# A change to a kernel

A Trainium2 kernel in raw Bass. Each change is traced through the code before it is run; then its result is given, and at the end why.

## The inputs

From the reference program:

~~~python
D_MODEL = 4096
BATCH = 1
SEQ = 256
DEPTH = 2
HEAD_DIM = 128
GRID_W = 64
Q_BLOCK = 128
NORM_EPS = 1e-6
NEG_INF = -1e30
A_HEADS = 16
A_KV_HEADS = 4
ROPE_THETA = 10000.0
B_HEADS = 16
NA_ROWS_MAX = 8
NA_COLS = 16
C_HEADS = 32
C_KV_HEADS = 8
C_WINDOW = 128
A_Q = A_HEADS * HEAD_DIM
A_KV = A_KV_HEADS * HEAD_DIM
B_W = B_HEADS * HEAD_DIM
AB_WIDTH = A_Q + B_W
AB_IN = A_Q + 2 * A_KV + 3 * B_W + AB_WIDTH
C_Q = C_HEADS * HEAD_DIM
C_KV = C_KV_HEADS * HEAD_DIM
C_IN = C_Q + 2 * C_KV + C_Q
N_EVEN = (DEPTH + 1) // 2
N_ODD = DEPTH // 2
kernel_name = "hybrid_gqa_natten_swa_gated_encoder"
_drawn_inputs = setup_inputs
def setup_inputs(seed: int = 0) -> dict:
    key = jax.random.key(seed)
    ks = jax.random.split(key, 12)
    f32 = jnp.float32
    x = jax.random.normal(ks[0], (BATCH, SEQ, D_MODEL), f32)
    norm_w = 1.0 + 0.02 * jax.random.normal(ks[1], (DEPTH, D_MODEL), f32)
    w_in_ab = jax.random.normal(ks[2], (N_EVEN, D_MODEL, AB_IN), f32) * D_MODEL ** -0.5
    w_out_ab = jax.random.normal(ks[3], (N_EVEN, AB_WIDTH, D_MODEL), f32) * AB_WIDTH ** -0.5
    q_norm_a = 1.0 + 0.02 * jax.random.normal(ks[4], (N_EVEN, HEAD_DIM), f32)
    k_norm_a = 1.0 + 0.02 * jax.random.normal(ks[5], (N_EVEN, HEAD_DIM), f32)
    rpb_b = 0.1 * jax.random.normal(ks[6], (N_EVEN, B_HEADS, 2 * NA_ROWS_MAX - 1, 2 * NA_COLS - 1), f32)
    w_in_c = jax.random.normal(ks[7], (N_ODD, D_MODEL, C_IN), f32) * D_MODEL ** -0.5
    w_out_c = jax.random.normal(ks[8], (N_ODD, C_Q, D_MODEL), f32) * C_Q ** -0.5
    sink_c = 0.5 * jax.random.normal(ks[9], (N_ODD, C_HEADS), f32)
    final_norm_w = 1.0 + 0.02 * jax.random.normal(ks[10], (D_MODEL,), f32)
    return {"x": x, "norm_w": norm_w, "w_in_ab": w_in_ab, "w_out_ab": w_out_ab,
            "q_norm_a": q_norm_a, "k_norm_a": k_norm_a, "rpb_b": rpb_b,
            "w_in_c": w_in_c, "w_out_c": w_out_c, "sink_c": sink_c,
            "final_norm_w": final_norm_w}
def setup_inputs(seed=0):
    import zlib
    import numpy as np
    out = dict(_drawn_inputs(seed))
    spreads = {}
    factors = {'norm_w': 8.0,
     'q_norm_a': 8.0,
     'k_norm_a': 8.0,
     'rpb_b': 7.11,
     'sink_c': 5.417,
     'final_norm_w': 2.852}
    for name, (base, spread) in spreads.items():
        noise = np.random.default_rng([zlib.crc32(name.encode()), seed]).standard_normal(out[name].shape)
        drawn = base * np.exp(spread * noise) if base else spread * noise
        out[name] = __import__('jax').numpy.asarray(drawn.astype(out[name].dtype))
    for name, factor in factors.items():
        out[name] = (out[name] * factor).astype(out[name].dtype)
    return out
~~~

## The kernel

This version passes the check below. Parts that the changes do not touch are left out, as marked.

~~~python
from contextlib import ExitStack
import numpy as np
import concourse.bass as bass
from concourse import mybir
ALU = mybir.AluOpType
ACT = mybir.ActivationFunctionType
AX_X = mybir.AxisListType.X
F32 = mybir.dt.float32
F32R = mybir.dt.float32r
P = 128
SEQ = 256
TT = SEQ // P
DM = 4096
KC = DM // P
HD = 128
GRP = 512
HB = GRP // HD
# ... lines 18 to 23 left out
A_HEADS, A_KV_HEADS, B_HEADS, C_HEADS, C_KV_HEADS = 16, 4, 16, 32, 8
# ... lines 25 to 29 left out
B_Q = A_V + A_KV_HEADS * HD
B_K = B_Q + B_HEADS * HD
B_V = B_K + B_HEADS * HD
AB_GATE = B_V + B_HEADS * HD
# ... lines 34 to 37 left out
NB = KC
LATE = 2
EARLY = KC // 2 - LATE
BLOCKS = ([(0, c) for c in range(EARLY)] + [(1, c) for c in range(EARLY)]
          + [(0, EARLY + c) for c in range(LATE)] + [(1, EARLY + c) for c in range(LATE)])
IN_TURN = [(g, c) for g in range(2) for c in range(KC // 2)]
STARTING = ([(g, c) for c in range(4) for g in range(2)] + [(g, c) for g in range(2) for c in range(4, EARLY)]
            + [(g, EARLY + c) for g in range(2) for c in range(LATE)])
RING = 4
# ... lines 47 to 69 stand in the diff
SQUARES_AT = range(14, 30, 2)
TABLES_AT = range(18, 26)
SPINS = 9
QB = 32
NQ = P // QB
# ... lines 75 to 81 stand in the diff
HEAD_STEP = 1
HEAD_GAP = 6
BIAS_AT = range(4, 28, HEAD_GAP)
TO_PROBS, TO_TURN, TO_FETCH, TO_HI, TO_PT, TO_PV, TO_Y, TO_REST = 1, 2, 4, 6, 7, 7, 8, 9
OUT_PIECES = ((0, GRP), (GRP, 2 * GRP), (2 * GRP, 4 * GRP), (4 * GRP, 6 * GRP), (6 * GRP, DM))
END = NB - RING
# ... lines 88 to 91 left out
class Pair:
    def __init__(self, w, cols, out, side, before, batch=None, x_batch=None, v=None, quads=None,
                 heads=0, heads_step=0, combine=(), spare=None):
        self.w, self.cols, self.out, self.side, self.before = w, cols, out, side, before
        self.batch0, self.x_batch0, self.v0 = batch, x_batch, v
        self.turns = BOTH_TURNS if side in ("qk", "h") else ()
        if side in ("k_norm", "k"):
            self.turns += (K_NORM_TURN if side == "k_norm" else K_TURN,)
        if out == "qg":
            self.turns += (A_TURN if w == "in_ab" else C_TURN,)
        self.x_uses = len(self.turns)
        self.second_uses = sum(turn[0] for turn in self.turns)
        self.blocks = IN_TURN if out in ("qg", "vg") else STARTING if before is None else BLOCKS
        self.quads, self.combine, self.spare = {}, combine, spare or out
# ... lines 106 to 111 stand in the diff
            start = next((q for q in self.quads if q <= b < q + QUAD), None)
            self.op.append(op)
            self.ring_op.append(op if start is None else op + 2 * (b - start))
            if start is None:
                self.freed.append(op + 1)
                op += 1
            else:
# ... lines 119 to 128 stand in the diff
                return k, q, b - q
        return None
    def at(self, i):
        self.i = i
        self.n = self.n0 + self.n_step * i
        self.o = self.o0 + self.o_step * i
        self.quad_n = self.quad0 + self.quad_step * i
        self.folds = self.folds0 + self.folds_step * i
        self.pair_w = self.pair_w0 + self.pair_w_step * i
        self.heads = self.heads0 + self.heads_step * i
# ... lines 139 to 146 left out
def plan():
    g = GRP
    out_cols = lambda p0: ((2 * g * p0, 2 * g), (2 * g * p0 + g, 2 * g))
    a = lambda j: ((A_Q + g * j, g), (AB_GATE + g * j, g))
    qk = lambda j: ((B_Q + g * j, g), (B_K + g * j, g))
    vg = lambda j: ((B_V + g * j, g), (AB_GATE + A_HEADS * HD + g * j, g))
    c = lambda j: ((C_Q + g * j, g), (C_GATE + g * j, g))
    kvc = lambda j: ((C_K + g * j, g), (C_V + g * j, g))
    loops = [
        (1, [Pair("in_ab", ((A_K, 0), (A_V, 0)), "kv", "none", None)]),
# ... lines 157 to 185 stand in the diff
        for k, p in enumerate(pairs):
            p.n0, p.n_step, p.x00, p.x_step = n + k, len(pairs), at_x, x_step
            p.last = False
            p.o0, p.o_step = at_op, sum(q.op[NB] for q in pairs)
            p.quad0, p.quad_step = at_quad, sum(len(q.quads) for q in pairs)
            p.folds0, p.folds_step = at_fold, sum(FOLDS for q in pairs if q.quads)
            at_op += p.op[NB]
# ... lines 193 to 198 stand in the diff
            p.second00, p.second_step = at_second, second_step
            at_second += p.second_uses
        n += rounds * len(pairs)
        ops += rounds * pairs[0].o_step
        quads += rounds * pairs[0].quad_step
        folds += rounds * pairs[0].folds_step
        x += rounds * x_step
        second += rounds * second_step
# ... lines 207 to 249 left out
def build(nc, x, x_cols, w_in_ab, w_out_ab, w_in_c, w_out_c, norm_cols, q_norm, k_norm, final_w, bias_b, sinks,
# ... lines 251 to 258 left out
    with ExitStack() as ctx:
# ... lines 260 to 263 left out
        def place(name, shape, dt, at=None):
            size = int(np.prod(shape[1:])) * 4
            where = top[0] if at is None else at
            if at is None:
                top[0] += (size + 31) // 32 * 32
                assert top[0] <= base + arena_bytes - 32, (name, top[0] - base)
            return nc.alloc_sbuf_tensor_at(name, shape, dt, offset=where), where
        h_hi, h_at = place("h_hi", [P, KC, SEQ], F32R)
        h_lo, h_lo_at = place("h_lo", [P, KC, SEQ], F32R)
        y_hi, y_at = place("y_hi", [P, KC, SEQ], F32R)
        y_lo, y_lo_at = place("y_lo", [P, KC, SEQ], F32R)
        raw, _ = place("raw", [P, RING, 2, GRP], F32)
        w_hi, _ = place("w_hi", [P, RING, 2, GRP], F32R)
        w_lo, _ = place("w_lo", [P, RING, 2, GRP], F32R)
        za, _ = place("za", [P, TT, GRP], F32)
        zb, _ = place("zb", [P, TT, GRP], F32)
# ... lines 280 to 285 left out
        pick_hi, _ = place("pick_hi", [P, TT, HD], F32R)
        pick_lo, _ = place("pick_lo", [P, TT, HD], F32R)
# ... lines 288 to 292 left out
        norm_w, _ = place("norm_w", [P, 2, KC], F32)
        sink, _ = place("sink", [P, C_HEADS], F32)
        neg_sink, _ = place("neg_sink", [P, C_HEADS], F32)
        slope, _ = place("slope", [P, C_HEADS], F32)
        sq_cols, _ = place("sq_cols", [P, TT, 8], F32)
        sq_sum, _ = place("sq_sum", [P, TT], F32)
        sq_part, _ = place("sq_part", [P, TT], F32)
        var, _ = place("var", [P, TT * HB], F32)
        minus_half, _ = place("minus_half", [P, TT * HB], F32)
        rms, _ = place("rms", [P, TT], F32)
        head_rms, _ = place("head_rms", [P, TT * HB], F32)
        head_sum, _ = place("head_sum", [P, TT * HB], F32)
        q_scale, _ = place("q_scale", [P, TT * HB], F32)
        neg_max, _ = place("neg_max", [P, TT], F32)
        exp_bias, _ = place("exp_bias", [P, TT], F32)
        sums, _ = place("sums", [P, TT], F32)
        sink_term, _ = place("sink_term", [P, TT], F32)
        total, _ = place("total", [P, TT], F32)
        inv_sum, _ = place("inv_sum", [P, TT], F32)
        warm, _ = place("warm", [P, 1], F32)
        xT, _ = place("xT", [P, KC, SEQ], F32, at=y_at)
        x_in, _ = place("x_in", [P, TT, DM], F32, at=y_at + KC * SEQ * 4)
        spin, _ = place("spin", [P, GRP], F32R, at=p_at)
        x_fin, _ = place("x_fin", [P, TT, DM], F32, at=h_at)
        fin_w, _ = place("fin_w", [P, DM], F32, at=h_at + TT * DM * 4)
        swap, _ = place("swap", [P, TT, GRP], F32, at=q_at)
        head_stage, _ = place("head_stage", [P, NQ, HEAD_X, QB], F32, at=headT_at)
        head_land, _ = place("head_land", [P, NQ, HEAD_X, QB], F32, at=land_at)
        landing, _ = place("landing", [P, NQ, TURN_X, QB], F32, at=headT_at)
        q_stage, _ = place("q_stage", [P, NQ, TURN_X, QB], F32, at=q_at)
        k_stage, _ = place("k_stage", [P, NQ, TURN_X, QB], F32, at=k_at)
        h_stage, _ = place("h_stage", [P, NQ, TURN_X, QB], F32, at=k_lo_at)
        rope_swap, _ = place("rope_swap", [P, TT, GRP], F32, at=y_at + (KC - HB) * SEQ * 4)
        y, _ = place("y", [P, SEQ], F32, at=t_at + 2 * TT * HD * 4)
        norm_bc, _ = place("norm_bc", [P, 2, HD], F32, at=p_at)
        row = lambda at, k: at + k * SEQ * 4
# ... lines 329 to 331 left out
        last = KC - 4
        sums_of = {
# ... lines 334 to 336 left out
            "x2": mixes("sum_x2", (row(h_lo_at, last), row(h_lo_at, last - 4)),
                        (row(h_lo_at, last - 8), row(h_lo_at, last - 12))),
        }
        spares = lambda name, *ats: tuple(
            tuple(place(f"{name}{k}_{part}", [P, 2, GRP], F32R, at=at)[0] for part, at in zip(("hi", "lo"), pair))
            for k, pair in enumerate(ats))
        spare_of = {
            "vg": spares("spare_ab", (v_at, v_lo_at), (row(y_at, last - 4), row(y_lo_at, last - 4))),
            "x1": spares("spare_x1", (v_at, v_lo_at), (row(h_at, last - 8), row(h_lo_at, last - 8))),
            "x1_end": spares("spare_end", (v_at, v_lo_at), (row(h_at, last - 4), row(h_lo_at, last - 4))),
            "qg": spares("spare_c", (row(y_at, last - 12), row(y_lo_at, last - 12)),
# ... lines 348 to 353 stand in the diff
        mix_t, _ = place("mix_t", [P, 2, GRP], F32, at=p_at)
        mix_of = {"vg": (za, zb), "qg": (mix_q, zb), "x1": (mix_q, mix_t), "x2": (mix_q, mix_t)}
        bias, _ = place("bias", [P, TT, SEQ], F32, at=t_at)
        dist, _ = place("dist", [P, TT, SEQ], F32, at=t_at)
        cos_q, sin_q, cos_k, sin_k = (table[:, k] for k in range(4))
        proj = [[ctx.enter_context(nc.psum_tensor(f"proj{g}{t}", [P, GRP], F32)) for t in range(TT)]
                for g in range(2)]
        sc_ps = ctx.enter_context(nc.psum_tensor("sc_ps", [P, TT, SEQ], F32))
# ... lines 362 to 368 stand in the diff
        q_of = lambda tile, i, t: tile[:, t * HB + i]
        def k_of(tile, kv):
            heads = tile[:].rearrange("p (t h) n -> p t h n", t=TT)
            return heads[:, :, kv] if isinstance(kv, int) else \
                heads[:, :, bass.ds(kv, 1)].rearrange("p t a n -> p t (a n)")
        def sem(name):
            return ctx.enter_context(nc.semaphore(name))
        x_loaded = [sem(f"x_loaded{k}") for k in range(DM // GRP)]
# ... lines 377 to 383 left out
        res_loaded = [sem("res_loaded0"), sem("res_loaded1")]
# ... lines 385 to 389 left out
        block_done = sem("block_done")
        last_tile = sem("last_tile")
        drained = [sem("drained0"), sem("drained1")]
# ... lines 393 to 402 left out
        m1_copied = sem("m1_copied")
        folded = sem("folded")
# ... lines 405 to 418 left out
        probs_ready = sem("probs_ready")
# ... lines 420 to 440 left out
        def turn_tiles(p, k):
            if p.side == "h":
                return (za, zb)[k], (k_stage, h_stage)[k], None, None
# ... lines 444 to 452 stand in the diff
                return w_hi[:, slot], w_lo[:, slot]
            return [tile[:] for tile in spare_of[p.spare][r // 2 % 2]]
        def scratch_of(p):
            parts, sums = (za, zb) if p.out in ("vg", "qg") else (parts_v, sums_v)
# ... lines 457 to 460 left out
        def _(sp):
# ... lines 462 to 464 left out
            def load_xT(k):
                first, last_k = XT_PIECES[k]
                sp.dma_start(xT[:, first:last_k], x_cols[:, first:last_k]).then_inc(xT_loaded[k], 16)
# ... lines 468 to 483 left out
            def load_bias(p, i):
                head = (p.batch - 4) * HB + i
                sp.wait_ge(maxima, maxima_after("B", p.batch * HB + i - 1))
# ... lines 487 to 495 left out
            def put_head(p, i):
                sp.wait_ge(head_turned, p.batch * HB + i + 1)
# ... lines 498 to 501 left out
            def body(p):
                w = weights[p.w]
                for b, (g, c) in enumerate(p.blocks):
                    if b >= RING and p.quad_at(b - RING) is not None and p.quad_at(b - RING)[2] < 3:
                        k, _, part = p.quad_at(b - RING)
                        sp.wait_ge(mixed, QUAD * (p.quad_n + k) + part + 1)
# ... lines 508 to 536 left out
                    if p.side == "h" and p.batch0 is None:
                        if b in (8, 10):
                            k = (b - 8) // 2
                            sp.wait_ge(drained[k], 2 * p.n)
                            first = (p.x_batch0 + p.i) * 2 * GRP + k * GRP
# ... lines 542 to 553 left out
                    if p.n0 == X1_FIRST and b in (10, 30):
# ... lines 555 to 559 left out
                        sp.dma_start((za, zb)[k][:], x_rows[:, :, k * GRP:(k + 1) * GRP]).then_inc(res_loaded[k], 16)
# ... lines 561 to 563 left out
                    if p.out == "x2" and b in FIN_AT:
                        k = FIN_AT.index(b)
                        if p.n0 == X2_FIRST and k == 0:
                            sp.wait_ge(block_done, p.o)
# ... lines 568 to 597 left out
        def _(act):
# ... lines 599 to 601 left out
            def split_hi_first():
                for j in range(2):
# ... lines 604 to 607 left out
                    nc.scalar.activation(w_hi[:, 0, j], raw[:, 0, j], ACT.Copy).then_inc((half_w_hi, hi_ready)[j], 1)
                for j in range(2):
                    act.wait_ge(half_loaded[2 + j], 16)
                    nc.scalar.activation(w_hi[:, 1, j], raw[:, 1, j], ACT.Copy).then_inc((half_w_hi, hi_ready)[j], 1)
# ... lines 612 to 619 left out
            def raw_landed(p, m):
                slot = m % RING
                act.wait_ge(raw_loaded[slot], 16 * (p.n * (NB // RING) + m // RING + (slot > 1)))
            def split_hi_at(p, b):
# ... lines 624 to 627 left out
                slot = m % RING
# ... lines 629 to 631 left out
                if not (isinstance(n, int) and n < RING):
                    act.wait_ge(block_done, slot_free_after(p, m))
                raw_landed(p, m)
                nc.scalar.activation(w_hi[:, slot], raw[:, m % RING], ACT.Copy).then_inc(hi_ready, 1)
                act.wait_ge(hi_ready, n + 1)
            def quad_hi(p, k, start, part):
# ... lines 638 to 641 left out
                def hi(r, source, count=1):
                    if r % 2 == 0:
                        act.wait_ge(block_done, slot_free_after(p, start + r // 2))
                    elif r == 5:
                        act.wait_ge(block_done, n + 2)
                    elif earlier is not None:
                        act.wait_ge(block_done, earlier + (6 if r == 1 else 4))
                    elif r == 1:
                        act.wait_ge(block_done, p.o)
                        act.wait_ge(folded, p.folds)
                        act.wait_ge(sums_split, p.combined + (1 if p.combine else 0))
                    dst, _ = weights_of(p, start, r)
                    nc.scalar.activation(dst, source, ACT.Copy).then_inc(hi_ready, count)
# ... lines 655 to 665 left out
                if part == 3:
# ... lines 667 to 669 left out
                    hi(5, mix[:])
                    act.wait_ge(mixed, mixes_done + 4)
                    hi(6, b21, 2)
            def copy_m1(p, b):
# ... lines 674 to 680 stand in the diff
                        hi, _ = sums_of[stage][quad]
                        act.wait_ge(sums_made, 4 * (p.combined + k + 1))
                        _, sums = scratch_of(p)
                        nc.scalar.activation(hi[:], sums, ACT.Copy).then_inc(sums_hi, 1)
# ... lines 685 to 691 stand in the diff
                        nc.scalar.activation(v_hi[:, t], src[:], ACT.Copy, scale=scale).then_inc(v_hi_ready, 1)
                    elif g == 1 and out in ("qg", "vg"):
                        nc.scalar.activation(zb[:, t], src[:], ACT.Silu, scale=scale).then_inc(drained[g], 1)
                    else:
                        nc.scalar.activation((za, zb)[g][:, t], src[:], ACT.Copy, scale=scale).then_inc(drained[g], 1)
            act.wait_ge(minus_half_set, 1)
            nc.scalar.activation(warm[:], minus_half[:, 0:1], ACT.Copy)
            act.wait_ge(norm_loaded, 16)
            split_hi_first()
            def body(p):
                for b in range(NB):
# ... lines 703 to 720 left out
                    if b == 0 and p.before not in (None, "x1", "x2"):
                        drain(p, 1, p.before)
# ... lines 723 to 739 left out
            def attend(p, b):
                i = head_at(p, b, TO_PROBS)
                if i is not None:
# ... lines 743 to 750 left out
                    last.then_inc(probs_ready, 1)
                if head_at(p, b, TO_PROBS) == 0 and p.side in ("A", "C"):
                    act.wait_ge(drained[1], 2 * p.n)
                    if p.batch0 > 0:
                        act.wait_ge(pv_done, p.batch * HB)
                    cols = bass.ds(kv_head(p) * HD, HD)
                    nc.scalar.activation(pick_hi[:], v_hi[:, :, cols].bitcast(F32), ACT.Copy).then_inc(v_picked, 1)
                    nc.scalar.activation(pick_lo[:], v_lo[:, :, cols].bitcast(F32), ACT.Copy).then_inc(v_picked, 1)
# ... lines 759 to 771 left out
                if i is not None:
                    h = p.batch * HB + i
                    row = (p.batch - (8 if p.side == "C" else 0)) * HB + i
# ... lines 775 to 786 left out
        def _(dve):
            def split_lo(p, b):
# ... lines 789 to 792 left out
                slot = m % RING
# ... lines 794 to 800 left out
            def quad_lo(p, k, start, part):
# ... lines 802 to 806 left out
                def lo(r, source, count=1):
                    hi, dst = weights_of(p, start, r)
                    dve.wait_ge(hi_ready, n + r + 1)
                    minus(dst, source, hi.bitcast(F32)).then_inc(lo_ready, count)
                if part == 0:
                    lo(0, b11)
                if part == 1:
                    second = (start + 1) % RING
                    dve.wait_ge(raw_loaded[second], 16 * (p.n * (NB // RING) + (start + 1) // RING + (second > 1)))
# ... lines 816 to 835 left out
            def make_sums(p, b):
                for k, (at, stage, quad, c1) in enumerate(p.combine):
# ... lines 838 to 847 left out
                    a_hi, a_lo = (y_hi, y_lo) if p.w in ("out_ab", "out_c") else (h_hi, h_lo)
                    dve.wait_ge(block_done, p.o)
# ... lines 850 to 859 left out
                    nc.vector.tensor_tensor(s1, a21, a22, ALU.add).then_inc(sums_made, 1)
                    dve.wait_ge(sums_made, done + 2)
                    nc.vector.tensor_tensor(s2, s1, a11, ALU.subtract).then_inc(sums_made, 1)
                    dve.wait_ge(sums_made, done + 3)
                    nc.vector.tensor_tensor(s4, a12, s2, ALU.subtract).then_inc(sums_made, 1)
# ... lines 865 to 887 stand in the diff
                for j in range(2):
                    k = 2 * m + j
                    last = nc.vector.scalar_tensor_tensor(h_lo[:, k], xT[:, k], norm_w[:, 0, k:k + 1],
# ... lines 891 to 913 left out
            def first_squares(b):
# ... lines 915 to 922 left out
                if b == SQUARES_AT[-1] + 1:
                    dve.wait_ge(squared, 8)
                    nc.vector.tensor_reduce(sq_sum[:], sq_cols[:], AX_X, ALU.add).then_inc(squared, 1)
                    dve.wait_ge(squared, 9)
                    nc.vector.tensor_scalar(var[:, 0:TT], sq_sum[:], 1.0 / DM, EPS, ALU.mult, ALU.add).then_inc(var_ready, 1)
# ... lines 928 to 940 left out
            def rope(p, part, for_k):
# ... lines 942 to 944 left out
                heads = za[:].rearrange("p t (h d) -> p (t h) d", d=HD)
                if part == 0:
# ... lines 947 to 951 left out
                    nc.vector.tensor_tensor(rope_swap[:], za[:], za[:], ALU.mult).then_inc(roped, 1)
                if part == 1:
                    dve.wait_ge(roped, s + 1)
                    nc.vector.tensor_reduce(head_sum[:], rope_swap[:].rearrange("p t (h d) -> p (t h) d", d=HD), AX_X,
                                            ALU.add).then_inc(roped, 1)
                    dve.wait_ge(roped, s + 2)
                    nc.vector.tensor_scalar(var[:], head_sum[:], 1.0 / HD, EPS, ALU.mult, ALU.add).then_inc(var_ready, 1)
# ... lines 959 to 973 left out
                if part == 4:
                    dve.wait_ge(roped, s + 7)
                    nc.vector.tensor_tensor(za[:], za[:], rope_swap[:], ALU.add).then_inc(roped, 1)
# ... lines 977 to 983 left out
            def attend(p, b):
                i = head_at(p, b, TO_PROBS)
                if i is not None:
# ... lines 987 to 989 left out
                    if p.side == "B":
                        dve.wait_ge(bias_loaded, 16 * ((p.batch - 4) * HB + i + 1))
# ... lines 992 to 994 left out
                    if p.side == "C":
                        nc.vector.scalar_tensor_tensor(sc_ps[:], dist[:], slope[:, bass.ds(h - 32, 1)], sc_ps[:],
                                                       ALU.mult, ALU.add).then_inc(maxima, 1)
                        dve.wait_ge(maxima, m + 1)
                    dst = exp_bias if p.side == "B" else neg_max
                    nc.vector.tensor_reduce(dst[:], sc_ps[:], AX_X, ALU.max, negate=True).then_inc(maxima, 1)
# ... lines 1001 to 1023 left out
                if i is not None:
                    h = p.batch * HB + i
                    dve.wait_ge(probs_ready, h + 1)
                    if p.side == "C":
                        nc.vector.tensor_tensor(total[:], sums[:], sink_term[:], ALU.add).then_inc(inverses, 1)
                        dve.wait_ge(inverses, inverses_after("C", h) - 1)
                    nc.vector.reciprocal(inv_sum[:], (total if p.side == "C" else sums)[:]).then_inc(inverses, 1)
# ... lines 1031 to 1042 left out
            def finish_y(p, b):
                i = head_at(p, b, TO_REST)
                if i is not None:
                    h = p.batch * HB + i
                    row = (p.batch - (8 if p.side == "C" else 0)) * HB + i
# ... lines 1048 to 1051 left out
            def turn(p, k):
# ... lines 1053 to 1055 left out
                elif p.side == "A":
                    dve.wait_ge(roped, ROPE_STEPS * (p.batch + 3))
# ... lines 1058 to 1080 left out
            def add_x1(p, g, n):
                dve.wait_ge(block_done, p.o + p.op[p.done0] if g == 0 else p.o)
                dve.wait_ge(res_loaded[g], 16 * (n - X1_FIRST + 1))
                for t in range(TT):
                    z = (za, zb)[g]
                    nc.vector.tensor_tensor(z[:, t], proj[g][t][:], z[:, t], ALU.add).then_inc(drained[g], 1)
            def square_x1(p, g):
# ... lines 1088 to 1096 left out
                nc.vector.tensor_tensor(sq_sum[:], sq_sum[:], sq_part[:], ALU.add).then_inc(summed, 1)
            def add_x2(p, g, n, groups):
                s = 4 * (2 * (n - X2_FIRST) + g)
                first = groups * GRP
                cols = bass.ds(first, GRP)
                dve.wait_ge(block_done, p.o + p.op[p.done0] if g == 0 else p.o)
                if not isinstance(s, int) or s:
                    dve.wait_ge(x2_steps, s)
                for t in range(TT):
                    nc.vector.tensor_tensor(za[:, t], proj[g][t][:], x_fin[:, t, cols], ALU.add).then_inc(drained[g], 1)
# ... lines 1107 to 1112 left out
                nc.vector.tensor_tensor(sq_sum[:], sq_sum[:], sq_part[:], ALU.add).then_inc(x2_steps, 1)
                for t in range(TT):
                    nc.vector.tensor_tensor(x_fin[:, t, cols], za[:, t], fin_w[:, cols], ALU.mult).then_inc(x2_steps, 1)
            def body(p):
                for b in range(NB):
# ... lines 1118 to 1123 left out
                    if p.side in ("A", "B", "C"):
                        finish_y(p, b)
                        if p.side == "C" and p.batch0 == 8 and b == 0:
                            dve.wait_ge(dist_loaded, 16)
                        attend(p, b)
                    if p.n0 == 0 and b + AHEAD < NB and p.blocks[b + AHEAD][0] == 0:
# ... lines 1130 to 1137 stand in the diff
                        drain_v(p, 1, p.n - 1)
                    if b == p.done0 and p.out == "vg":
                        drain_v(p, 0, p.n)
                    if b == 0 and p.before == "x1":
                        add_x1(p, 1, p.n - 1)
                    if b == 0 and p.before == "x2":
                        add_x2(p, 1, p.n - 1, (p.n - 1 - X2_FIRST) * 2 + 1)
                    if b == p.done0 and p.out == "x1":
# ... lines 1146 to 1161 left out
            for t in range(TT):
                one = slice(t, t + 1)
                for g in range(2):
# ... lines 1165 to 1169 left out
                    nc.vector.tensor_tensor_reduce(swap[:, g], za[:, g], za[:, g], 1.0, 0.0, ALU.mult, ALU.add,
                                                   sq_part[:, one]).then_inc(end_squared, 1)
# ... lines 1172 to 1180 left out
                nc.vector.tensor_tensor(x_fin[:, t, cols], za[:, 1], fin_w[:, cols], ALU.mult).then_inc(x2_steps, 1)
# ... lines 1182 to 1188 left out
        def _(pe):
            def three_passes(dst, hi, lo, r_hi, r_lo, start, stop, more=False):
                nc.tensor.matmul(dst, hi, r_hi, start=start, stop=False, skip_group_check=more)
                nc.tensor.matmul(dst, hi, r_lo, start=False, stop=False, skip_group_check=more)
                return nc.tensor.matmul(dst, lo, r_hi, start=False, stop=stop, skip_group_check=more)
# ... lines 1194 to 1196 left out
            def first_blocks(g):
                for j in range(2):
# ... lines 1199 to 1206 left out
                    for dst, toks in tiles:
                        nc.tensor.matmul(dst, h_lo[:, j, toks], w_hi[:, g, j], start=False, stop=False)
                    pe.wait_ge((half_w_lo, lo_ready)[j], g + 1)
                    for dst, toks in tiles:
                        last = nc.tensor.matmul(dst, h_hi[:, j, toks], w_lo[:, g, j], start=False, stop=False)
                last.then_inc(block_done, 1)
            def product(p, b):
                g, c = p.blocks[b]
# ... lines 1215 to 1224 stand in the diff
                    pe.wait_ge(x_split, H_FIRST_X + c // 2 + 1)
                if p.n0 in (X1_FIRST, X2_FIRST) and g == 0:
                    first = 0 if p.n0 == X1_FIRST else 32
                    pe.wait_ge(y_split, first + 2 * c + 2)
                for j, t in [(j, t) for j in range(2) for t in range(TT)]:
                    if (j, t) == (1, 0) and p.side in ("A", "B", "C"):
                        values(p, b)
# ... lines 1232 to 1239 stand in the diff
                c1, c2 = p.quads[start]
                hi, lo = (y_hi, y_lo) if p.w in ("out_ab", "out_c") else (h_hi, h_lo)
                s_hi, s_lo = sums_of[p.out][k]
                (x11, x21), (x12, x22) = proj
                opens, closes = k == 0, start == p.last_quad
                of_tile = lambda c, t: [[tile[:, 2 * c + j, t * P:(t + 1) * P] for tile in (hi, lo)] for j in range(2)]
                of_sum = lambda r: [[tile[:, r, j] for tile in (s_hi, s_lo)] for j in range(2)]
                def times(r, left, dst, first, final, count=1):
# ... lines 1248 to 1271 stand in the diff
                    toks = slice(t * P, (t + 1) * P)
                    for b in range(END, NB):
                        g, c = p.blocks[b]
                        if t == 0:
                            pe.wait_ge(lo_ready, p.o + p.op[b] + 1)
                        for j in range(2):
                            k = 2 * c + j
                            last = three_passes(proj[g][t][:], y_hi[:, k, toks], y_lo[:, k, toks], w_hi[:, b % RING, j],
                                                w_lo[:, b % RING, j], False, k == KC - 1, True)
                        if c == KC // 2 - 1:
                            last.then_inc(last_tile, 1)
            def attend(p, b):
                kv = kv_head(p)
                i = head_at(p, b, 0)
                if i is not None:
# ... lines 1287 to 1292 stand in the diff
                    for t in range(TT):
                        last = three_passes(sc_ps[:, t].rearrange("p (t n) -> p t n", t=TT), q_of(qT_hi, i, t),
                                            q_of(qT_lo, i, t), k_hi, k_lo, True, True)
                    last.then_inc(scored, 1)
            def values(p, b):
                i = head_at(p, b, TO_PV)
                if i is not None:
                    h = p.batch * HB + i
# ... lines 1301 to 1305 left out
                    else:
                        cols, hi, lo = slice(0, HD), pick_hi, pick_lo
                        if i == 0:
                            pe.wait_ge(v_picked, 2 * (p.batch + 1 - (0 if p.side == "A" else 4)))
# ... lines 1310 to 1361 left out
def kernel(**inputs):
# ... lines 1363 to 1382 left out
    for name, val in arrays.items():
        ins[f"in_{name}"] = np.ascontiguousarray(val)
        aps.append(nc.dram_tensor(f"in_{name}", val.shape, mybir.dt.from_np(val.dtype), kind="ExternalInput").ap())
# ... lines 1386 to 1389 left out
~~~

## The check

Each version is built for the chip and then run in the instruction-level simulator with its race detector on. The run must end, and the outputs must be finite and agree with the reference within bounds. A version can fail by a data race, a semaphore race, a deadlock, NaN or inf, wrong values, a read of memory that it has not written, or a refusal by the build. The simulator fills memory that was never written with NaN and refuses most reads of bytes that still belong to an earlier tile. The race detector takes semaphore waits and drains, with what follows from them, as order. Queue order serves between TensorE's matmuls and transposes, except in the row-tile case below; on another engine it does not order a compute instruction's write after an earlier compute instruction's read, whatever the distance. It also counts as data races, when nothing orders them, two engines on one PSUM bank and 32-partition quadrant, reads included; two matmuls from different row tiles of one tiling mode into one bank and quadrant; and two Pool instructions in which different Q7 cores both read or both write the same 16 partitions, the cores being counted from each operand's start partition. A wait on an engine's compute instruction covers its earlier compute instructions. Most reads of SBUF or PSUM bytes last written under another tensor's name are refused, padding included.

## Change 1, to the kernel above

~~~diff
--- before.py
+++ after.py
@@ -47,23 +47,24 @@
 AHEAD = 2
 QUAD = 4
 OPS = 8
-FOLDS = 7
+FOLDS = 8
 def with_quads(first, second, end=()):
     blocks, quads = [], {}
-    for e in first:
-        if isinstance(e, tuple):
-            c1, c2 = e
-            quads[len(blocks)] = e
-            blocks += [(0, c1), (1, c1), (1, c2), (0, c2)]
-        else:
-            blocks.append((0, e))
-    return blocks + [(1, c) for c in second] + list(end), quads
+    for g, part in enumerate((first, second)):
+        for e in part:
+            if isinstance(e, tuple):
+                c1, c2 = e
+                quads[len(blocks)] = e
+                blocks += [(0, c1), (1, c1), (1, c2), (0, c2)]
+            else:
+                blocks.append((g, e))
+    return blocks + list(end), quads
 REST1, REST2 = [0, 1, *range(4, KC // 2)], [0, 1, *range(6, KC // 2)]
-VG_QUADS = with_quads([*REST1[:12], (2, 3), *REST1[12:]], REST1)
-X1_QUADS = with_quads([*REST1[:12], (2, 3), *REST1[12:]], REST1)
-TWO_QUADS = with_quads([*REST2[:5], (2, 3), *REST2[5:9], (4, 5), *REST2[9:]], REST2)
-LAST_QUADS = with_quads([*REST2[:3], (2, 3), *REST2[3:7], (4, 5), *REST2[7:-2]], REST2[:-2],
-                        [(g, EARLY + c) for g in range(2) for c in range(LATE)])
+ONE_QUAD = with_quads([*REST1[:12], (2, 3), *REST1[12:]], REST1)
+TWO_QUADS = with_quads([*REST2[:6], (2, 3), *REST2[6:], (4, 5)], REST2)
+LATE_QUADS = with_quads([*REST2, (2, 3)], [*REST2[:6], (4, 5), *REST2[6:]])
+LAST_QUAD = with_quads([*REST1[:5], (2, 3)], REST1[:-2],
+                       [(0, c) for c in REST1[5:-2]] + [(g, EARLY + c) for g in range(2) for c in range(LATE)])
 XT_PIECES = ((0, 1), (1, 2)) + tuple((k, k + 2) for k in range(2, KC, 2))
 ORDERED = 10
 X_AT = range(11, 27, 2)
@@ -75,7 +76,7 @@
 HEAD_X = 3 * TT
 TURN_X = TT * HB
 BOTH_TURNS = ((0, 0, 2, 5), (1, 3, 6, 9))
-K_NORM_TURN, K_TURN = (0, 5, 7, 10), (0, 0, 2, 9)
+K_NORM_TURN, K_TURN = (0, 5, 7, 10), (0, 0, 2, 12)
 A_TURN, C_TURN = (1, 25, 28, 31), (1, 24, 28, 31)
 K_ROPE_AT, Q_ROPE_AT = (0, 1, 2, 3, 4), (17, 18, 19, 23, 24)
 SP_LEAD = 5
@@ -106,6 +107,8 @@
         if quads is not None:
             self.blocks, self.quads = quads
         self.done0 = self.blocks.index((0, KC // 2 - 1)) + 1
+        if quads is not None:
+            self.done0 = max(self.done0, max(self.quads) + QUAD)
         self.heads0, self.heads_step = heads, heads_step
         self.op, self.ring_op, self.freed, op = [], [], [], 0
         for b in range(NB):
@@ -119,10 +122,12 @@
                 self.freed.append(op + OPS)
                 op += OPS if b == start + QUAD - 1 else 0
         self.op.append(op)
-        self.second_at = None
+        self.late_first = None
         if self.quads:
             self.last_quad = max(self.quads)
-            self.second_at = next(b for b in range(self.last_quad + QUAD, NB) if self.blocks[b][0] == 1)
+            late = [b for b in range(self.last_quad + QUAD, NB) if self.blocks[b][0] == 0]
+            self.late_first = late[0] if late and self.blocks[late[0] - 1][0] == 1 else None
+            self.fold0_at = self.done0 if self.late_first is None else self.last_quad + QUAD + 1
     def quad_at(self, b):
         for k, q in enumerate(self.quads):
             if q <= b < q + QUAD:
@@ -157,29 +162,32 @@
         (1, [Pair("in_ab", a(0), "qg", "k_norm", "kv", v=0)]),
         (3, [Pair("in_ab", a(1), "qg", "A", "qg", batch=0)]),
         (1, [Pair("in_ab", qk(0), "qk", "A", "qg", batch=3)]),
-        (1, [Pair("in_ab", vg(0), "vg", "qk", "qk", v=1, quads=VG_QUADS, heads=16, combine=((5, "vg", 0, 2),))]),
+        (1, [Pair("in_ab", vg(0), "vg", "qk", "qk", v=1, quads=ONE_QUAD, heads=16, combine=((5, "vg", 0, 2),))]),
         (2, [Pair("in_ab", qk(1), "qk", "B", "vg", batch=4),
-             Pair("in_ab", vg(1), "vg", "qk", "qk", v=2, quads=VG_QUADS, heads=20, heads_step=4)]),
+             Pair("in_ab", vg(1), "vg", "qk", "qk", v=2, quads=ONE_QUAD, heads=20, heads_step=4)]),
         (1, [Pair("in_ab", qk(3), "qk", "B", "vg", batch=6)]),
         (1, [Pair("in_ab", vg(3), "vg", "qk", "qk", v=4)]),
         (1, [Pair("out_ab", out_cols(0), "x1", "B", "vg", batch=7)]),
-        (1, [Pair("out_ab", out_cols(1), "x1", "h", "x1", x_batch=0, quads=X1_QUADS, heads=32,
-                  combine=((6, "x1", 0, 2), (26, "x1", 1, 4)))]),
-        (1, [Pair("out_ab", out_cols(2), "x1", "h", "x1", x_batch=1, quads=TWO_QUADS, heads=32)]),
-        (1, [Pair("out_ab", out_cols(3), "x1", "h", "x1", x_batch=2, quads=X1_QUADS, heads=32, spare="x1_end")]),
+        (1, [Pair("out_ab", out_cols(1), "x1", "h", "x1", x_batch=0, quads=ONE_QUAD, heads=32,
+                  combine=((3, "x1", 0, 2), (7, "x1", 1, 4)))]),
+        (1, [Pair("out_ab", out_cols(2), "x1", "h", "x1", x_batch=1, quads=LATE_QUADS, heads=32)]),
+        (1, [Pair("out_ab", out_cols(3), "x1", "h", "x1", x_batch=2, quads=ONE_QUAD, heads=32, spare="x1_end")]),
         (1, [Pair("in_c", kvc(0), "kv", "h", "x1", x_batch=3, combine=((15, "qg", 0, 2), (19, "qg", 1, 4)))]),
         (1, [Pair("in_c", c(0), "qg", "k", "kv", v=5, quads=TWO_QUADS, heads=32)]),
-        (3, [Pair("in_c", c(1), "qg", "C", "qg", batch=8)]),
+        (1, [Pair("in_c", c(1), "qg", "C", "qg", batch=8)]),
+        (2, [Pair("in_c", c(2), "qg", "C", "qg", batch=9)]),
         (1, [Pair("in_c", kvc(1), "kv", "C", "qg", batch=11)]),
         (1, [Pair("in_c", c(4), "qg", "k", "kv", v=6, quads=TWO_QUADS, heads=48)]),
-        (3, [Pair("in_c", c(5), "qg", "C", "qg", batch=12)]),
+        (1, [Pair("in_c", c(5), "qg", "C", "qg", batch=12)]),
+        (2, [Pair("in_c", c(6), "qg", "C", "qg", batch=13)]),
         (1, [Pair("out_c", out_cols(0), "x2", "C", "qg", batch=15)]),
-        (1, [Pair("out_c", out_cols(1), "x2", "none", "x2", quads=X1_QUADS, heads=64,
-                  combine=((6, "x2", 0, 2), (26, "x2", 1, 4)))]),
+        (1, [Pair("out_c", out_cols(1), "x2", "none", "x2", quads=ONE_QUAD, heads=64,
+                  combine=((3, "x2", 0, 2), (7, "x2", 1, 4)))]),
         (1, [Pair("out_c", out_cols(2), "x2", "none", "x2", quads=TWO_QUADS, heads=64)]),
-        (1, [Pair("out_c", out_cols(3), "x2", "none", "x2", quads=LAST_QUADS, heads=64)]),
+        (1, [Pair("out_c", out_cols(3), "x2", "none", "x2", quads=LAST_QUAD, heads=64)]),
     ]
     n = x = second = ops = quads = folds = combined = 0
+    quads_before = False
     for rounds, pairs in loops:
         x_step, second_step = sum(p.x_uses for p in pairs), sum(p.second_uses for p in pairs)
         at_x, at_second, at_op, at_quad, at_fold = x, second, ops, quads, folds
@@ -193,6 +201,8 @@
             at_quad += len(p.quads)
             p.pair_w0, p.pair_w_step = at_fold // FOLDS, sum(1 for q in pairs if q.quads)
             at_fold += FOLDS if p.quads else 0
+            p.after_quads = quads_before
+            quads_before = bool(p.quads)
             p.combined = combined
             combined += len(p.combine)
             at_x += p.x_uses
@@ -348,6 +358,7 @@
                          (row(y_at, last - 8), row(y_lo_at, last - 8))),
             "x2": spares("spare_x2", (k_at, k_lo_at), (v_at, v_lo_at)),
         }
+        folds_c = [place(f"folds_c{k}", [P, TT, GRP], F32, at=row(y_at, last - 12 + 4 * k))[0] for k in range(2)]
         parts_v, _ = place("parts_v", [P, TT, GRP], F32, at=v_at)
         sums_v, _ = place("sums_v", [P, TT, GRP], F32, at=v_lo_at)
         mix_q, _ = place("mix_q", [P, 2, GRP], F32, at=q_lo_at)
@@ -362,7 +373,7 @@
         o_bank = ctx.enter_context(nc.psum_tensor("o_bank", [P, GRP], F32))
         o_ps = o_bank[:, :SEQ]
         m1, m6 = (ctx.enter_context(nc.psum_tensor(name, [P, GRP], F32)) for name in ("m1", "m6"))
-        m7 = o_bank
+        m7, m5 = o_bank, sc_ps[:].rearrange("p t n -> p (t n)")
         flat = lambda tile: tile[:].rearrange("p a x r -> p (a x r)")
         by_tokens = lambda ap: ap.rearrange("p q t r -> p t q r")
         gateT = by_tokens(head_land[:, :, 2 * TT:])
@@ -444,9 +455,9 @@
             if p.side == "qk":
                 return (za, zb)[k], (q_stage, k_stage)[k], (qT_hi, kT_hi)[k], (qT_lo, kT_lo)[k]
             return za, (k_stage, q_stage)[k], (kT_hi, qT_hi)[k], (kT_lo, qT_lo)[k]
-        def folds_of(p):
-            one, two = (zb, za) if p.out in ("vg", "qg") else (parts_v, sums_v)
-            return one[:, 0], one[:, 1], two[:, 0]
+        def folds_of(out):
+            one, two = {"vg": (zb, za), "qg": folds_c}.get(out, (parts_v, sums_v))
+            return one[:, 0], one[:, 1], two[:, 0], two[:, 1]
         def weights_of(p, start, r):
             if r % 2 == 0:
                 slot = (start + r // 2) % RING
@@ -674,7 +685,7 @@
                 if p.quads and b == p.last_quad + QUAD:
                     act.wait_ge(folded, p.folds)
                     act.wait_ge(block_done, p.o + p.op[p.last_quad] + OPS)
-                    nc.scalar.activation(folds_of(p)[0], m1[:], ACT.Copy).then_inc(m1_copied, 1)
+                    nc.scalar.activation(folds_of(p.out)[0], m1[:], ACT.Copy).then_inc(m1_copied, 1)
             def sums_hi_at(p, b):
                 for k, (at, stage, quad, _) in enumerate(p.combine):
                     if b == at + 1:
@@ -685,7 +696,9 @@
             def drain(p, g, out):
                 act.wait_ge(block_done, p.o + p.op[p.done0] if g == 0 else p.o)
                 if g == 0 and p.quads:
-                    act.wait_ge(folded, p.folds + FOLDS)
+                    act.wait_ge(folded, p.folds + 6)
+                if g == 1 and p.after_quads:
+                    act.wait_ge(folded, p.folds)
                 for t in range(TT):
                     src, scale = proj[g][t], rms[:, t:t + 1]
                     if (g, out) in ((0, "vg"), (1, "kv")):
@@ -865,23 +878,36 @@
             def fold(p, b):
                 add = lambda dst, a, b: nc.vector.tensor_tensor(dst, a, b, ALU.add).then_inc(folded, 1)
                 (x11, x21), (x12, x22) = [[bank[:] for bank in group] for group in proj]
-                f1, f2, f3 = folds_of(p)
+                if b == 0 and p.after_quads:
+                    _, f2, _, f4 = folds_of(p.before)
+                    dve.wait_ge(folded, p.folds - 2)
+                    dve.wait_ge(block_done, p.o)
+                    add(x12, x12, f2)
+                    add(x22, x22, f4)
+                    dve.wait_ge(folded, p.folds)
+                if not p.quads:
+                    return
+                f1, f2, f3, f4 = folds_of(p.out)
                 if b == p.last_quad + QUAD:
                     dve.wait_ge(m1_copied, p.pair_w + 1)
                     dve.wait_ge(block_done, p.o + p.op[p.last_quad] + OPS)
                     add(f2, m6[:], f1)
                     dve.wait_ge(folded, p.folds + 1)
                     add(f3, m7[:], f2)
-                if b == p.last_quad + QUAD + 1:
                     dve.wait_ge(folded, p.folds + 2)
-                    add(f2, x22, f2)
-                    dve.wait_ge(folded, p.folds + 3)
-                    add(x22, x22, f3)
-                    add(x12, x12, f2)
-                if b == p.second_at:
-                    dve.wait_ge(block_done, p.o + p.op[p.second_at])
+                    add(f2, m5, f2)
+                    add(f4, m5, f3)
+                if b == p.fold0_at:
+                    dve.wait_ge(folded, p.folds + 4)
+                    dve.wait_ge(block_done, p.o + p.op[p.fold0_at if p.late_first is None else p.last_quad + QUAD])
                     add(x11, x11, f1)
                     add(x21, x21, f3)
+                    dve.wait_ge(folded, p.folds + 6)
+                if b == p.late_first:
+                    dve.wait_ge(folded, p.folds + 6)
+                    dve.wait_ge(block_done, p.o + p.op[p.late_first])
+                    add(x12, x12, f2)
+                    add(x22, x22, f4)
                     dve.wait_ge(folded, p.folds + FOLDS)
             def first_x(m):
                 dve.wait_ge(first_hi, m + 1)
@@ -1130,8 +1156,7 @@
                         first_x(p.blocks[b + AHEAD][1])
                     make_sums(p, b)
                     split_lo(p, b)
-                    if p.quads:
-                        fold(p, b)
+                    fold(p, b)
                     if p.n0 == 0:
                         first_squares(b)
                     if b == 0 and p.before == "kv":
@@ -1215,10 +1240,10 @@
                 hi, lo = (y_hi, y_lo) if p.w in ("out_ab", "out_c") else (h_hi, h_lo)
                 slot = b % RING
                 pe.wait_ge(lo_ready, p.o + p.op[b] + 1)
-                if p.quads and b == p.second_at:
-                    pe.wait_ge(folded, p.folds + 5)
-                elif c == 0 and p.n0 > 0:
+                if c == 0 and p.n0 > 0:
                     pe.wait_ge(drained[g], 2 * p.n)
+                if p.quads and b == p.late_first:
+                    pe.wait_ge(folded, p.folds + 6)
                 if p.n0 == 0 and g == 0:
                     pe.wait_ge(first_split, c + 1)
                 if p.n0 == X1_FIRST + 4 and g == 0:
@@ -1232,8 +1257,8 @@
                     k = 2 * c + j
                     toks = slice(t * P, (t + 1) * P)
                     last = three_passes(proj[g][t][:], hi[:, k, toks], lo[:, k, toks], w_hi[:, slot, j],
-                                        w_lo[:, slot, j], k == 0 and not (p.quads and g == 1),
-                                        k == KC - 1 or b + 1 == p.second_at and j == 1, bool(p.quads) and g == 1)
+                                        w_lo[:, slot, j], k == 0 and not (p.quads and (g, t) == (1, 0)),
+                                        k == KC - 1, bool(p.quads))
                 last.then_inc(block_done, 1)
             def quad(p, k, start, part):
                 n = p.o + p.op[start]
@@ -1248,24 +1273,25 @@
                     right_hi, right_lo = weights_of(p, start, r)
                     pe.wait_ge(lo_ready, n + r + 1)
                     for j, (a_hi, a_lo) in enumerate(left):
-                        last = three_passes(dst[:], a_hi, a_lo, right_hi[:, j], right_lo[:, j],
-                                            first and j == 0, final and j == 1)
+                        last = three_passes(dst, a_hi, a_lo, right_hi[:, j], right_lo[:, j],
+                                            first and j == 0, final and j == 1, True)
                     last.then_inc(block_done, count)
                 if part == 0:
                     if opens:
                         pe.wait_ge(drained[1], 2 * p.n)
                         pe.wait_ge(y_made, p.heads)
+                        pe.wait_ge(probs_ready, p.heads)
                         pe.wait_ge(sums_split, p.combined + (1 if p.combine else 0))
-                    times(0, of_tile(c1, 0), m1, opens, closes)
-                    times(1, of_sum(3), x12, opens, closes)
+                    times(0, of_tile(c1, 0), m1[:], opens, closes)
+                    times(1, of_sum(3), x12[:], opens, False)
                 if part == 1:
-                    times(2, of_sum(0), x22, opens, closes)
-                    times(3, of_sum(2), m7, opens, closes)
+                    times(2, of_sum(0), m5, opens, closes)
+                    times(3, of_sum(2), m7[:], opens, closes)
                 if part == 2:
-                    times(4, of_tile(c2, 0), x11, False, False)
-                    times(5, of_sum(1), m6, opens, closes)
+                    times(4, of_tile(c2, 0), x11[:], False, False)
+                    times(5, of_sum(1), m6[:], opens, closes)
                 if part == 3:
-                    times(6, of_tile(c2, 1), x21, False, False, 2)
+                    times(6, of_tile(c2, 1), x21[:], False, False, 2)
             def last_blocks(p):
                 pe.wait_ge(folded, p.folds + FOLDS)
                 for t in range(TT):
@@ -1287,6 +1313,8 @@
                     h = p.batch * HB + i
                     if i == 0:
                         pe.wait_ge(x_split, p.x0)
+                        if p.after_quads:
+                            pe.wait_ge(folded, p.folds - 2)
                     if p.batch0 > 0 or i > 0:
                         pe.wait_ge(probs_ready, h)
                     k_hi, k_lo = (k_of(tile, i if p.side == "B" else kv) for tile in (kT_hi, kT_lo))
~~~

### Trace

1. Hunks in diff order.
   - `FOLDS` goes 7 to 8. `with_quads` allows quads in either list, and the quad layouts other than ONE_QUAD are new.
   - `K_TURN` ends at 12.
   - `done0` is raised to the last quad's end. `second_at` becomes `late_first` and `fold0_at`.
   - The pair list changes: combines move to 3 and 7, and the c loops are split.
   - `after_quads` is added.
   - `folds_c` is placed on y rows. `m5` is `sc_ps`. `folds_of` gains f4.
   - ACT `drain` waits change, DVE `fold` is rewritten, and the call is unconditional.
   - PE `product` and `quad` get new waits, flags and destinations. PE `attend` gets a `folded` wait.

2. Layouts. `REST1` has 14 entries and `REST2` 12.
   - ONE_QUAD: 12+4+2+14 = 32, quad at 12, (0,15) at 17, `done0` 18.
   - TWO_QUADS: quads at 6 and 16, (0,15) at 15, `done0` = max(16, 20) = 20.
   - LATE_QUADS: quads at 12 and 22, `done0` = max(12, 26) = 26.
   - LAST_QUAD: 5+4+12+7+4 = 32, quad at 5, END blocks 28..31 are (0,14), (0,15), (1,14), (1,15).
   - `late_first`: ONE_QUAD has late[0]=16, but block 15 is the quad's (0,c2), so None. TWO and LATE have no late g0 block. LAST has late[0]=21 after a g1 block, so 21, with `fold0_at` 10.

3. Fold arithmetic. f1 = m1, f2 = m6+f1, f3 = m7+f2, then f2 = m5+f2 and f4 = m5+f3. x11 adds f1, x21 adds f3, x12 adds f2, x22 adds f4. The old code built the same sums, with m5 held in x22. Increments are 1, 2, 3, 4, 5, 6, then 7, 8. The f2 overwrite waits for `p.folds + 2`, so f3's read of f2 is complete. `fold0` waits for +4. Every dependency is covered by a count.

4. Who supplies 7 and 8? Without `late_first`, the next pair at b=0 waits `p.folds - 2`, its `p.folds` being 8 higher, and then `block_done, p.o`. In the two-round loop [qk(1), vg(1)], qk follows vg(0) first and vg(1) second, so `after_quads` is True both times. c(1) and c(5) are separated from their loops, whose later rounds have no quads before them. The batches run 8, then 9 and 10, then 11; and 12, then 13 and 14, then 15. Counts agree.

5. PE opening of banks. x12 = proj[1][0] is opened by the first quad's `times(1, ..., opens, False)`. `product` suppresses start only for (g,t) = (1,0). x22 is opened at g=1, c=0, t=1 by k == 0. In all four layouts the first quad precedes the first g=1 block. x11 and x21 are opened by (0,0), ahead of every quad. The Trainium skill's PSUM page says a first_mm clears bits over the whole bank, and no start falls into a bank already accumulating.

6. Does PE continue safely on DVE-written x11 in LAST_QUAD? DVE adds at b=10 after `block_done` covers op[9], while PE works on g=1 banks. PE waits `folded, p.folds + 6` at 21. Vector writes leave has_written set, so later matmuls add. x12 and x22 are added at 21 while PE runs g=0, and `last_blocks` waits for all 8. Does DVE read a group that never had stop? Stop has no hardware effect, and `bool(p.quads)` now passes `skip_group_check` on all of them. How the builder treats that read is not in the printed lines.

7. Is m5 in `sc_ps` free? It is 2×256 fp32 = 2048 bytes, one bank. Opening waits for `probs_ready, p.heads`, that is 16, 20, 24, 32, 48, 64, matching finished heads. The next attention waits `folded, p.folds - 2`, after both m5 reads (+3, +4), and m7's read is at +2. Closed.

8. `folds_c`: `last` = 28, so tiles sit on y rows 16..19 and 20..23, 4 KiB each, the hi halves of `spare_c`. m1's copy and f2/f3 writes wait for `p.op[p.last_quad] + OPS`, after the last spare read. c(4)'s following pair writes batch 12 to y rows 16 upward. ACT's drain at its b=0 waits `folded, p.folds`, past DVE's reads of f2 and f4, and the y writes come later. za is no longer a qg fold tile, so `drain(0)` may write it.

9. vg folds remain in zb and za. `drain(1)` writes zb only after `folded, p.folds`. f4 = za[:,1] has the same last users as f3. g0 of vg drains to v, so f4 survives. For x1 and x2 the folds lie in v; the next pair's r=1 spare write waits `folded, p.folds`, and r=3 follows it. kvc(0)'s sums at 15 follow DVE's own wait at b=0.

10. Combines at 3 and 7. The scratch is `parts_v`/`sums_v`, overlapping the x1 spare used by the quad at 12. `sums_split, p.combined + 1` covers only the first combine: can the spare overwrite the second's scratch? ACT's sums hi runs at b=8 after `sums_made` 4*(combined+2), so the reads of parts are over. The lo spare is DVE's write after `hi_ready`. The mix behind r=1 is a later DVE instruction than the second split if that split runs near b=9; its position is left out. A gap of 4 between combines is also what kvc(0) has. No printed failure.

11. Deadlock. DVE at b splits blocks up to b+2 before `fold`, and `fold` needs only blocks below b. PE's wait at 21 needs DVE's b=10. At b=0, ACT `drain(1)` needs `fold`, which needs only the previous pair's PE work. For TWO_QUADS, `last_quad + QUAD` equals `done0` at 20: ACT's drain(0) waits +6, which needs its own m1 copy. The relative order of those calls in the ACT body is left out; copy before drain is required. On DVE, `fold` visibly stands before the drains.

12. PE reuse of x12/x22: `c == 0` waits `drained[g]`, and `quad` waits `drained[1]`. ACT drains wait `folded` first; DVE's `add_x1`/`add_x2` follow `fold`'s final wait. `K_TURN` at 12 precedes `C_TURN` at 24, so the staging order stands.

13. Weighing: no printed line gives a certain fault. The riskiest new access is the delayed x12/x22 add in the next pair; it is closed by `dve.wait_ge(block_done, p.o)` together with the drain's `act.wait_ge(folded, p.folds)`. Residual risk lies in the unseen ACT call order at b=20 and in hidden timings tied to `done0` = 26. The forecast is a pass.

Verdict before the run: it passes the check (chance of passing: 71 in 100).

### Result

The version passed the check. It also gave the right result on a Trainium2 chip.

## Why change 1 passed

A near version failed with a data race:

~~~text
RaceCondition: Single-core race (core 0)
READ(proj00) without proper synchronization with prior op WRITE(proj00) which is DVE instruction #1064, but this READ is only synchronized with DVE instructions through #1063.
Prior Instruction I-10619 : DVE TensorTensor wait:S[block_done]>=482 out=[dt.float32@proj00_set:[[512, 128], [1, 512]]] in=[dt.float32@proj00_set:[[512, 128], [1, 512]], dt.float32@parts_v_141_set:[[1024, 128], [1, 512]]] op=AluOpType.add  update:S[folded]++1
[cut]
~~~

From that version to this one:

~~~diff
--- before.py
+++ after.py
@@ -170,5 +170,5 @@
         (1, [Pair("out_ab", out_cols(0), "x1", "B", "vg", batch=7)]),
         (1, [Pair("out_ab", out_cols(1), "x1", "h", "x1", x_batch=0, quads=ONE_QUAD, heads=32,
-                  combine=((6, "x1", 0, 2), (26, "x1", 1, 4)))]),
+                  combine=((3, "x1", 0, 2), (7, "x1", 1, 4)))]),
         (1, [Pair("out_ab", out_cols(2), "x1", "h", "x1", x_batch=1, quads=LATE_QUADS, heads=32)]),
         (1, [Pair("out_ab", out_cols(3), "x1", "h", "x1", x_batch=2, quads=ONE_QUAD, heads=32, spare="x1_end")]),
@@ -183,5 +183,5 @@
         (1, [Pair("out_c", out_cols(0), "x2", "C", "qg", batch=15)]),
         (1, [Pair("out_c", out_cols(1), "x2", "none", "x2", quads=ONE_QUAD, heads=64,
-                  combine=((6, "x2", 0, 2), (26, "x2", 1, 4)))]),
+                  combine=((3, "x2", 0, 2), (7, "x2", 1, 4)))]),
         (1, [Pair("out_c", out_cols(2), "x2", "none", "x2", quads=TWO_QUADS, heads=64)]),
         (1, [Pair("out_c", out_cols(3), "x2", "none", "x2", quads=LAST_QUAD, heads=64)]),
@@ -903,4 +903,5 @@
                     add(x11, x11, f1)
                     add(x21, x21, f3)
+                    dve.wait_ge(folded, p.folds + 6)
                 if b == p.late_first:
                     dve.wait_ge(folded, p.folds + 6)
~~~

The easiest place to break is the handover of `x11` and `x21` from `fold` to `add_x1` on the same engine. When `late_first` is `None`, `fold0_at` equals `done0`. At that block DVE runs `add(x11, x11, f1)` and `add(x21, x21, f3)`, and later in the same trip `add_x1` for group 0 reads `proj[0][t]`. Its own waits are on `block_done` and `res_loaded`, and neither counts the fold. The added `dve.wait_ge(folded, p.folds + 6)` does.

The near version lacks that line. It also has its combines at 6 and 26 instead of 3 and 7; they write `parts_v` and `sums_v`, not `proj00`, so the message does not concern them. Its message names a DVE add on `proj00` with a `parts_v` input after `block_done` 482. By the printed list, the pair `out_cols(1)` has `p.o` = 460, and op[18] is 12 + 8 + 2 = 22, which gives 482: exactly `fold0_at` = 18. The reader is cut from the message; it is likely the first tensor op of `add_x1`.

The rule is the check's: waits and drains order accesses. The Trainium skill's Vector page agrees that the DVE pipeline drain does not make a same-engine read after write safe. In the old kernel the `x11` and `x21` adds were followed by `dve.wait_ge(folded, p.folds + FOLDS)`; the change leaves that wait under `late_first` only. ACT's `drain` has its own `folded` wait of +6. This version also gave the right result on the chip.

The trace in hindsight. The forecast was right. One sentence of step 9 is false: f4 does not have the same last users as f3. The last read of f3 is the x21 add inside its own pair, while f4 is read by the x22 add at b=0 of the next pair. The step's conclusion still holds, since g0 of vg drains to v. The trace did not reach the deciding place. Step 3 checked the counts inside `fold`, and step 12 followed `add_x1`/`add_x2` only for x12/x22, where the final wait at b=0 serves. The group 0 read of x11 and x21 at `done0` was never traced, and step 13 named the delayed x12/x22 add instead. Steps 10 and 11 rested partly on left-out lines, for the second sums split and for the m1 copy standing before the ACT drain. Step 6 left open how the builder treats a read of a group without stop. The pass settles these for the build and the simulator.

To carry over. When a change has an in-place PSUM add on the Vector engine at the point where the same engine drains that bank, check that a wait that covers the add, or an explicit drain, stands between them. Waits on the matmul count and on DMA do not cover it, unless the engine that issued the counted matmul or DMA had itself waited for the add.
